# A change to a kernel

A Trainium2 kernel in Tile. Each change is traced through the code before it is run; then its result is given, and at the end why.

## The inputs

From the reference program:

~~~python
D_MODEL = 2048
BATCH = 1
SEQ = 256
DEPTH = 1
GLA_HEADS = 4
GLA_DK = D_MODEL // 8
GLA_DV = D_MODEL // 4
GLA_KEY_W = GLA_HEADS * GLA_DK
GLA_VAL_W = GLA_HEADS * GLA_DV
GLA_GATE_RANK = 16
GLA_GATE_TAU = 16.0
GLA_CHUNK = 64
CONV_CH = D_MODEL
CONV_WIDTH = 31
FFN_HIDDEN = (8 * D_MODEL + 3 * 256 - 1) // (3 * 256) * 256
RMS_EPS = 1e-6
LN_EPS = 1e-5
IN_SPLITS = (GLA_KEY_W, GLA_KEY_W, GLA_VAL_W, GLA_VAL_W, GLA_GATE_RANK, 2 * CONV_CH, 2 * D_MODEL)
IN_W = sum(IN_SPLITS)
kernel_name = 'hybrid_gla_conformer_conv_gated_merge'
_drawn_inputs = setup_inputs
def setup_inputs(seed: int = 0) -> dict:
    key = jax.random.key(seed)
    ks = jax.random.split(key, 19)
    L = DEPTH
    def nrm(k, shape, scale):
        return jax.random.normal(k, shape, jnp.float32) * scale
    return {
        'x': nrm(ks[0], (BATCH, SEQ, D_MODEL), 1.0),
        'norm_mix': 1.0 + nrm(ks[1], (L, D_MODEL), 0.02),
        'w_in': nrm(ks[2], (L, D_MODEL, IN_W), D_MODEL ** -0.5),
        'w_alpha2': nrm(ks[3], (L, GLA_GATE_RANK, GLA_KEY_W), GLA_GATE_RANK ** -0.5),
        'b_alpha2': nrm(ks[4], (L, GLA_KEY_W), 0.02),
        'gla_norm': 1.0 + nrm(ks[5], (L, GLA_VAL_W), 0.02),
        'w_o_gla': nrm(ks[6], (L, GLA_VAL_W, D_MODEL), GLA_VAL_W ** -0.5),
        'conv_w': nrm(ks[7], (L, CONV_WIDTH, CONV_CH), CONV_WIDTH ** -0.5),
        'conv_b': nrm(ks[8], (L, CONV_CH), 0.02),
        'conv_norm_g': 1.0 + nrm(ks[9], (L, CONV_CH), 0.02),
        'conv_norm_b': nrm(ks[10], (L, CONV_CH), 0.02),
        'w_pw2': nrm(ks[11], (L, CONV_CH, D_MODEL), CONV_CH ** -0.5),
        'b_pw2': nrm(ks[12], (L, D_MODEL), 0.02),
        'w_out': nrm(ks[13], (L, D_MODEL, D_MODEL), D_MODEL ** -0.5),
        'norm_ffn': 1.0 + nrm(ks[14], (L, D_MODEL), 0.02),
        'w_gate': nrm(ks[15], (L, D_MODEL, FFN_HIDDEN), D_MODEL ** -0.5),
        'w_up': nrm(ks[16], (L, D_MODEL, FFN_HIDDEN), D_MODEL ** -0.5),
        'w_down': nrm(ks[17], (L, FFN_HIDDEN, D_MODEL), FFN_HIDDEN ** -0.5),
        'norm_final': 1.0 + nrm(ks[18], (D_MODEL,), 0.02),
    }
def setup_inputs(seed=0):
    import zlib
    import numpy as np
    out = dict(_drawn_inputs(seed))
    spreads = {}
    factors = {'norm_mix': 3.376,
     'b_alpha2': 8.0,
     'gla_norm': 8.0,
     'conv_b': 16.455,
     'conv_norm_g': 56.408,
     'conv_norm_b': 62.876,
     'b_pw2': 42.136,
     'norm_ffn': 11.474,
     'norm_final': 8.073}
    for name, (base, spread) in spreads.items():
        noise = np.random.default_rng([zlib.crc32(name.encode()), seed]).standard_normal(out[name].shape)
        drawn = base * np.exp(spread * noise) if base else spread * noise
        out[name] = __import__('jax').numpy.asarray(drawn.astype(out[name].dtype))
    for name, factor in factors.items():
        out[name] = (out[name] * factor).astype(out[name].dtype)
    return out
~~~

## The kernel

This version passes the check below.

~~~python
from contextlib import ExitStack, nullcontext
from collections import deque
import concourse.bass as bass
from concourse import mybir
from concourse.masks import make_identity
from concourse._compat import with_exitstack
F32 = mybir.dt.float32
F32R = mybir.dt.float32r
AF = mybir.ActivationFunctionType
ALU = mybir.AluOpType
P = 128
T = 256
D = 2048
KT = D // P
HID = 5632
HT = HID // P
CW = 31
H = 4
NB = 512
Q0, K0, V0, R0, A0, U0, G0, GA0, GB0 = 0, 1024, 2048, 4096, 6144, 6160, 8208, 10256, 12304
P_MIX, P_CB, P_LG, P_LB, P_PB, P_GN, P_NF, P_BA = [i * 16 for i in range(8)]
LOOK = 4
RAW = 3
NA = 44
NPERS = 16
NF = 38
NX = 6
SEVEN = (2, 5, 7)
NS = 8
WARM = 10
BUD, BG, BO = 1.22, 0.95, 1.05
@with_exitstack
def trunk(ctx: ExitStack, tc, xT, par, convw, ws, wal2, nfin, out):
    nc = tc.nc
    cpool = ctx.enter_context(tc.tile_pool(name="cpool", bufs=1))
    pers = ctx.enter_context(tc.tile_pool(name="pers", bufs=NPERS))
    wpool = ctx.enter_context(tc.tile_pool(name="wpool", bufs=LOOK + 1))
    dpool = ctx.enter_context(tc.tile_pool(name="dpool", bufs=1, space=bass.MemoryType.DRAM))
    mx = ExitStack()
    apool = mx.enter_context(tc.tile_pool(name="apool", bufs=NA, reuse_waits="tile"))
    tpool = mx.enter_context(tc.tile_pool(name="tpool", bufs=8, reuse_waits="tile"))
    ffn = {}
    pacc = ctx.enter_context(tc.tile_pool(name="pacc", bufs=8, space=bass.MemoryType.PSUM))
    uid = [0]
    def nm(s):
        uid[0] += 1
        return f"{s}_{uid[0]}"
    def atile(shape, dt=F32, s="a"):
        if ffn:
            return ffn["f"].tile(shape, dt, tag="f", name=nm(s))
        return apool.tile(shape, dt, tag="a", name=nm(s))
    def ttile(s="t"):
        if ffn:
            return atile([P, T], F32, s)
        return tpool.tile([P, T], F32, tag="t", name=nm(s))
    def ptile(dt=F32, s="p"):
        return pers.tile([P, NB], dt, tag="p", name=nm(s))
    def misc(shape=(P, 512)):
        return pacc.tile(list(shape), F32, tag="acc", name=nm("m"))
    v, sc, pe = nc.vector, nc.scalar, nc.tensor
    pr = cpool.tile([P, 8 * 16], F32, tag="pr", name="pr")
    nc.scalar.dma_start(pr, par)
    ones = cpool.tile([P, P], F32, tag="ones", name="ones")
    v.memset(ones, 1.0 / D)
    onesh = cpool.tile([P, P], F32, tag="onesh", name="onesh")
    v.memset(onesh, 1.0 / 512)
    eps6 = cpool.tile([P, 1], F32, tag="eps6", name="eps6")
    v.memset(eps6, 1e-6)
    eps5 = cpool.tile([P, 1], F32, tag="eps5", name="eps5")
    v.memset(eps5, 1e-5)
    ident = cpool.tile([P, P], F32, tag="ident", name="ident")
    make_identity(nc, ident)
    warm = misc()
    for i in range(WARM):
        pe.matmul(warm[:, 0:P], lhsT=ones, rhs=ones, start=True, stop=True)
    cw = cpool.tile([P, KT, CW], F32, tag="cw", name="cw")
    wa = []
    alr = cpool.tile([16, T], F32, tag="alr", name="alr")
    rstd = cpool.tile([P, T], F32, tag="rstd", name="rstd")
    dummy = cpool.tile([P, 1], F32, tag="dummy", name="dummy")
    ss = cpool.tile([P, 2, 5], F32, tag="ss", name="ss")
    def pcol(off, i):
        return pr[:, off + i:off + i + 1]
    def split(dst, src):
        sc.copy(dst[:, 0:T], src)
        v.tensor_tensor(dst[:, T:2 * T], src, dst[:, 0:T].bitcast(F32), op=ALU.subtract)
    tick = [0]
    order = {}
    done = set()
    class Work:
        def __init__(self):
            self.steps, self.last = deque(), 0
        def add(self, cost, fn, delay=0):
            self.steps.append((cost, fn, delay))
        def mark(self, name):
            self.add(0.0, lambda: done.add(name))
        def ready(self):
            return self.steps and self.last + self.steps[0][2] <= tick[0]
        def step(self):
            cost, fn, _ = self.steps.popleft()
            with ExitStack() as es:
                for e in "vp":
                    if e in order:
                        es.enter_context(tc.issue_after(order[e]))
                fn()
            self.last = tick[0]
            return cost
        def drain(self, name):
            while name not in done:
                self.step()
    conv_w_, gla_w_ = Work(), Work()
    credit = [0.0]
    def pump(amount):
        tick[0] += 1
        credit[0] = min(credit[0] + amount, 3.0)
        while credit[0] > 0 and (gla_w_.ready() or conv_w_.ready()):
            q = gla_w_ if gla_w_.ready() else conv_w_
            credit[0] -= q.step()
    blocks = []
    def add_block(width, nk, form, xs, evac, before=None, budget=BUD):
        blocks.append(dict(width=width, nk=nk, form=form, xs=xs, evac=evac,
                           before=before, budget=budget))
    loads = []
    staged = {}
    nload = [0]
    raws = {}
    def load_next():
        i = nload[0]
        if i >= len(loads):
            half_ahead()
            return
        nload[0] += 1
        g, e, n, k, kp, width = loads[i]
        first = i < len(blocks[0]["chunks"])
        if 0 < i and first:
            x_load(k, kp)
        if first or e == 0:
            size = n if first else 2 * n
            raw = (atile([P, NB], s="raw") if kp == 1 else
                   wpool.tile([P, 4 * NB], F32, tag="raw", name=nm("raw"), bufs=RAW))
            with tc.issue_after(order["s"]) if "s" in order else nullcontext():
                d = nc.sync.dma_start(raw[:, 0:size], ws[g, :, e:e + size])
            raws["t"] = raw
            if i == 0:
                order["s"] = d.ins
        r0 = 0 if first else e
        r = raws["t"][:, r0:r0 + n]
        if i == 0:
            x_load(k, kp)
        hi, lo = (wpool.tile([P, kp, width], F32R, tag=t, name=nm(t)) for t in ("hi", "lo"))
        fl = lambda t: t.rearrange("p k n -> p (k n)")
        order["a"] = sc.copy(fl(hi), r).ins
        gs = [x_gain(j) for j in range(k, k + kp)] if first else []
        order["v"] = v.tensor_tensor(fl(lo), r, fl(hi).bitcast(F32), op=ALU.subtract).ins
        for x in gs:
            XU.append(atile([P, 2 * T], F32R, "xu"))
            with tc.issue_after(order["a"]), tc.issue_after(order["v"]):
                split(XU[-1], x)
        staged[i] = (hi, lo)
    def run_blocks():
        group = 0
        for b in blocks:
            b["first"] = len(loads)
            kp = 2 * NB // b["width"]
            b["chunks"] = [(k, kp) for k in range(0, b["nk"], kp)]
            if b is blocks[0]:
                b["chunks"] = [(k, 1) for k in range(NS)] + b["chunks"][NS // 2:]
            for k, kp in b["chunks"]:
                at = k * b["width"]
                loads.append((group + at // (4 * NB), at % (4 * NB), kp * b["width"], k, kp, b["width"]))
            group += b["nk"] * b["width"] // (4 * NB)
        for b in blocks:
            if b["before"]:
                b["before"]()
            nch = len(b["chunks"])
            nt = b["width"] // P if b["form"] != "A" else 2
            acc = {}
            def part(c, n):
                hi, lo = staged[b["first"] + c]
                if c == 0:
                    acc[n] = pacc.tile([P, NB], F32, tag="acc", name=nm("acc"))
                a = acc[n]
                k0, kp = b["chunks"][c]
                for kk in range(kp):
                    k = k0 + kk
                    st, en = k == 0, k == b["nk"] - 1
                    x = b["xs"]()[k]
                    if b["form"] == "A":
                        xh, xl = x[n] if isinstance(x, list) else (
                            x[:, i * T + n * P:i * T + (n + 1) * P] for i in range(2))
                        pe.matmul(a, lhsT=xh, rhs=hi[:, kk, :], start=st, stop=False)
                        pe.matmul(a, lhsT=xh, rhs=lo[:, kk, :], start=False, stop=False)
                        last = pe.matmul(a, lhsT=xl, rhs=hi[:, kk, :], start=False, stop=en)
                    else:
                        xh, xl = x[:, 0:T], x[:, T:2 * T]
                        wh = hi[:, kk, n * P:(n + 1) * P]
                        wl = lo[:, kk, n * P:(n + 1) * P]
                        if b["form"] == "M":
                            pe.matmul(a, lhsT=wh, rhs=x, start=st, stop=False)
                            last = pe.matmul(a[:, T:2 * T], lhsT=wl, rhs=xh, start=False, stop=en)
                        else:
                            a1 = a[:, 0:T]
                            pe.matmul(a1, lhsT=wh, rhs=xh, start=st, stop=False)
                            pe.matmul(a1, lhsT=wh, rhs=xl, start=False, stop=False)
                            last = pe.matmul(a1, lhsT=wl, rhs=xh, start=False, stop=en)
                order["p"] = last.ins
                if c == nch - 1:
                    b["evac"](n, acc.pop(n))
            for c in range(nch):
                while nload[0] + halves[0] <= b["first"] + c + LOOK:
                    load_next()
                for n in range(nt):
                    part(c, n)
                del staged[b["first"] + c]
                pump(b["budget"])
    def merged_sum(a, bias=None):
        t1 = ttile("ms")
        if bias is None:
            sc.copy(t1, a[:, 0:T])
        else:
            sc.activation(t1, a[:, 0:T], AF.Identity, bias=bias)
        t2 = ttile("mt")
        v.tensor_tensor(t2, a[:, T:2 * T], t1, op=ALU.add)
        return t2
    def rms_bcast(dst, acc_t, mat, eps):
        m = misc()
        pe.matmul(m[:, 0:T], lhsT=mat, rhs=acc_t, start=True, stop=True)
        s = ttile("rs")
        sc.activation(s, m[:, 0:T], AF.Sqrt, bias=eps)
        v.reciprocal(dst, s)
    xp = []
    XU = []
    X = []
    ssum = []
    def x_load(k0, kp):
        if k0 % 2 == 0:
            xp.append(atile([P, 2, T], s="x"))
        with tc.issue_after(order["s"]):
            d = nc.sync.dma_start(xp[-1][:, k0 % 2:k0 % 2 + kp, :], xT[:, k0:k0 + kp, :])
        order["s"] = d.ins
    def x_gain(k):
        g = ttile("xg")
        v.tensor_scalar(g, xp[k // 2][:, k % 2, :], pcol(P_MIX, k), None, op0=ALU.mult)
        return g
    def x_sq(i):
        def f():
            q = atile([P, 2, T], s="sq")
            sc.activation(q, xp[i], AF.Square)
            if ssum:
                o = atile([P, 2, T], s="ssum")
                v.tensor_tensor(o, ssum[-1], q, op=ALU.add)
                ssum.append(o)
            else:
                ssum.append(q)
        return f
    def x_fold():
        f = ttile("sf")
        v.tensor_tensor(f, ssum[-1][:, 0, :], ssum[-1][:, 1, :], op=ALU.add)
        ssum.append(f)
    def x_norm():
        for i in range(8):
            conv_w_.add(0.6, x_sq(i))
        conv_w_.add(0.4, x_fold)
        conv_w_.add(1.7, lambda: rms_bcast(rstd, ssum[-1], ones, eps6), 1)
        conv_w_.mark("rstd")
        with tc.issue_after(order["s"]):
            nc.sync.dma_start(cw, convw)
        for i in range(2):
            wa.append(atile([16, NB], s="wa"))
            nc.sync.dma_start(wa[i], wal2[:, i * NB:(i + 1) * NB])
        for k in range(KT):
            conv_w_.add(0.7, x_scaled(k))
        conv_w_.mark("x")
    def x_scaled(k):
        def f():
            s = ptile(F32R, "xs")
            t = ttile("xn")
            v.scalar_tensor_tensor(t, in0=xp[k // 2][:, k % 2, :], scalar=pcol(P_MIX, k), in1=rstd,
                                   op0=ALU.mult, op1=ALU.mult)
            split(s, t)
            X.append(s)
        return f
    U = {}
    YC = {}
    US = {}
    def u_tile(i):
        if i // 2 not in U:
            U[i // 2] = atile([P, 2, T], s="u")
        return U[i // 2][:, i % 2, :]
    NU = 2
    def val_evac(blk):
        def f(n, a):
            u = u_tile(4 * blk + n)
            sc.copy(u, a[:, 0:T])
            v.tensor_tensor(u, a[:, T:2 * T], u, op=ALU.add)
        return f
    def gate_evac(blk):
        def f(n, a):
            i = 4 * blk + n
            if blk == 0 and n == 0:
                conv_w_.drain("rstd")
            t = merged_sum(a)
            s = ttile("sg")
            if blk < NU:
                v.tensor_tensor(s, t, rstd, op=ALU.mult)
                sc.activation(s, s, AF.Sigmoid)
                v.tensor_tensor(s, s, rstd, op=ALU.mult)
            else:
                sc.activation(s, t, AF.Sigmoid)
            v.tensor_tensor(u_tile(i), u_tile(i), s, op=ALU.mult)
            if n % 2:
                conv(i // 2)
        return f
    def conv(p):
        def first(j):
            def f():
                if j == 0:
                    YC[p] = atile([P, 2, T], s="yc")
                i = 2 * p + j
                sc.activation(YC[p][:, j, :], u_tile(i), AF.Identity,
                              scale=cw[:, i, CW - 1:CW], bias=pcol(P_CB, i))
            return f
        def tap(d, j):
            def f():
                i = 2 * p + j
                y = YC[p][:, j, :]
                v.scalar_tensor_tensor(y[:, d:T], in0=u_tile(i)[:, 0:T - d],
                                       scalar=cw[:, i, CW - 1 - d:CW - d], in1=y[:, d:T],
                                       op0=ALU.mult, op1=ALU.add)
            return f
        conv_w_.add(0.0, first(0))
        conv_w_.add(0.0, first(1))
        for d in range(1, CW):
            for j in range(2):
                conv_w_.add(0.37, tap(d, j))
    def layernorm():
        tmp = {}
        mu = cpool.tile([P, T], F32, tag="mu", name="mu")
        rs = cpool.tile([P, T], F32, tag="lnrs", name="lnrs")
        def addup(src, i):
            def f():
                if i == 0:
                    return
                o = atile([P, 2, T], s="ls")
                v.tensor_tensor(o, tmp["s"] if i > 1 else src(0), src(i), op=ALU.add)
                tmp["s"] = o
            return f
        def fold():
            o = ttile("lf")
            v.tensor_tensor(o, tmp["s"][:, 0, :], tmp["s"][:, 1, :], op=ALU.add)
            tmp["f"] = o
        for i in range(8):
            conv_w_.add(0.6, addup(lambda j: YC[j], i))
        conv_w_.add(0.35, fold)
        def mean():
            m = misc()
            pe.matmul(m[:, 0:T], lhsT=ones, rhs=tmp["f"], start=True, stop=True)
            sc.copy(mu, m[:, 0:T])
        conv_w_.add(0, mean, 2)
        def center(i):
            def f():
                v.tensor_tensor(YC[i], YC[i], mu.unsqueeze(1).broadcast_to([P, 2, T]), op=ALU.subtract)
                q = atile([P, 2, T], s="lq")
                sc.activation(q, YC[i], AF.Square)
                tmp[i] = q
            return f
        for i in range(8):
            conv_w_.add(0.6, center(i))
            conv_w_.add(0.6, addup(lambda j: tmp[j], i))
        conv_w_.add(0.35, fold)
        conv_w_.add(1.7, lambda: rms_bcast(rs, tmp["f"], ones, eps5), 2)
        def scale(i):
            def f():
                v.tensor_tensor(YC[i], YC[i], rs.unsqueeze(1).broadcast_to([P, 2, T]), op=ALU.mult)
                for j in range(2):
                    t = 2 * i + j
                    s = ttile("us")
                    sc.activation(s, YC[i][:, j, :], AF.Silu, scale=pcol(P_LG, t), bias=pcol(P_LB, t))
                    US[t] = atile([P, 2 * T], F32R, "us")
                    split(US[t], s)
            return f
        for i in range(8):
            conv_w_.add(1.3, scale(i))
        conv_w_.mark("conv")
    QK = {}
    VT = {}
    SR = {}
    OG = {}
    def qk_evac(which, blk):
        def f_(n, a):
            h, j = (4 * blk + n) // 2, n % 2
            if j == 0:
                QK[which, h] = atile([P, 2, T], s=which)
            d = QK[which, h][:, j, :]
            f = 1.0 / 16 if which == "q" else 1.0
            sc.activation(d, a[:, 0:T], AF.Copy, scale=f)
            v.scalar_tensor_tensor(d, in0=a[:, T:2 * T], scalar=f, in1=d, op0=ALU.mult, op1=ALU.add)
        return f_
    def v_evac(h):
        def f(n, a):
            VT[h, n] = atile([P, NB], s="v")
            sc.copy(VT[h, n], a)
        return f
    def alr_evac(n, a):
        sc.copy(alr, a[0:16, 0:T])
    def pair_evac(store, fn, s, after=None):
        def mk(blk):
            def f(n, a):
                i = 4 * blk + n
                if i % 2 == 0:
                    store[i // 2] = atile([P, 2, T], s=s)
                sc.activation(store[i // 2][:, i % 2, :], merged_sum(a), fn)
                if after and n == 3:
                    after(blk)
            return f
        return mk
    ST = [dict() for _ in range(H)]
    def c4(t):
        return t.rearrange("p j (c s) -> p (j c) s", s=64)
    def gla_att(h):
        st = ST[h]
        def z():
            m = misc()
            st["m"] = m
            for j in range(2):
                i = 2 * h + j
                pe.matmul(m[:, j * T:(j + 1) * T], lhsT=wa[i // 4][:, i % 4 * P:(i % 4 + 1) * P],
                          rhs=alr, start=True, stop=True)
        def decay():
            mn = atile([P, 2, T], s="mn")
            ab = atile([P, 2, T], s="ab")
            m = st.pop("m")
            for j in range(2):
                i = 2 * h + j
                mj = m[:, j * T:(j + 1) * T]
                sc.activation(ab[:, j, :], mj, AF.Abs, bias=pcol(P_BA, i))
                v.tensor_scalar(mn[:, j, :], mj, pcol(P_BA, i), 0.0, op0=ALU.add, op1=ALU.min)
            sc.activation(ab, ab, AF.Exp, scale=-1.0)
            sc.activation(ab, ab, AF.Ln, bias=1.0)
            st.update(b=mn, ab=ab)
        def decay2():
            v.tensor_tensor(st["b"], st["b"], st.pop("ab"), op=ALU.subtract)
        def cum(d):
            def f():
                o = atile([P, 2, T], s="cs")
                a_, o_ = c4(st["b"]), c4(o)
                sc.copy(o_[:, :, 0:d], a_[:, :, 0:d])
                v.tensor_tensor(o_[:, :, d:64], a_[:, :, d:64], a_[:, :, 0:64 - d], op=ALU.add)
                st["b"] = o
            return f
        def keys():
            b = st.pop("b")
            eb = atile([P, 2, T], s="eb")
            sc.activation(eb, b, AF.Exp, scale=1.0 / 16)
            en = atile([P, 2, 2, 64], s="en")
            odd = b.rearrange("p j (c h s) -> p j c h s", h=2, s=64)[:, :, :, 1, :]
            for j in range(2):
                sc.activation(en[:, j], odd[:, j], AF.Exp, scale=-1.0 / 16)
            df = atile([P, 2, T], s="df")
            v.tensor_tensor(c4(df), c4(b)[:, :, 63:64].broadcast_to([P, 8, 64]), c4(b), op=ALU.subtract)
            st.update(eb=eb, en=en, df=df)
        def keys2():
            df = st.pop("df")
            dk = atile([P, 2, T], s="dk")
            sc.activation(dk, df, AF.Exp, scale=1.0 / 16)
            dq = atile([P, 2, 2, 64], s="dq")
            even = df.rearrange("p j (c h s) -> p j c h s", h=2, s=64)[:, :, :, 0, :]
            for j in range(2):
                sc.activation(dq[:, j], even[:, j], AF.Exp, scale=-1.0 / 16)
            st.update(dk=dk, dq=dq, qs=[], ks=[])
        def queries(j):
            def f():
                eb, q = (t[:, j, :].rearrange("p (c s) -> p c s", s=64) for t in (st["eb"], QK["q", h]))
                dq = st["dq"][:, j]
                a = atile([P, 6, 64], s="qs")
                v.tensor_tensor(a[:, 0:4:2, :], q[:, 0::2, :], dq, op=ALU.mult)
                v.tensor_tensor(a[:, 1:4:2, :], q[:, 1::2, :], eb[:, 1::2, :], op=ALU.mult)
                v.tensor_tensor(a[:, 4, :], q[:, 2, :], eb[:, 2, :], op=ALU.mult)
                v.tensor_scalar(a[:, 5, :], a[:, 3, :], eb[:, 2, 63:64], None, op0=ALU.mult)
                st["qs"].append(a)
            return f
        def prods(j):
            def f():
                eb, dk, k = (t[:, j, :].rearrange("p (c s) -> p c s", s=64)
                             for t in (st["eb"], st["dk"], QK["k", h]))
                en = st["en"][:, j]
                a = atile([P, 6, 64], s="ks")
                v.tensor_tensor(a[:, 0::4, :], k[:, 0::2, :], dk[:, 0::2, :], op=ALU.mult)
                v.tensor_tensor(a[:, 1::4, :], k[:, 1::2, :], en, op=ALU.mult)
                v.tensor_tensor(a[:, 3, :], k[:, 1, :], dk[:, 1, :], op=ALU.mult)
                v.tensor_scalar(a[:, 2, :], a[:, 0, :], eb[:, 1, 63:64], None, op0=ALU.mult)
                st["ks"].append(a)
            return f
        def att():
            m = misc()
            qs, ks = st.pop("qs"), st.pop("ks")
            for c, ko, qo in ((0, 0, 0), (1, 4, 2), (2, 2, 4)):
                for j in range(2):
                    pe.matmul(m[:, c * P:(c + 1) * P], lhsT=ks[j][:, ko:ko + 2, :],
                              rhs=qs[j][:, qo:qo + 2, :], start=j == 0, stop=j == 1)
            raw = atile([P, 3 * P], s="at")
            sc.copy(raw, m[:, 0:3 * P])
            two = raw[:, 0:2 * P].rearrange("p (a b) -> p a b", a=2)
            nc.gpsimd.affine_select(out=two, in_=two, pattern=[[0, 2], [1, P]], compare_op=ALU.is_ge,
                                    fill=0.0, base=0, channel_multiplier=-1)
            st["at"] = raw
            for x in ("eb", "en", "dk", "dq"):
                st.pop(x)
        gla_w_.add(0.0, z, 1)
        gla_w_.add(0.7, decay, 1)
        gla_w_.add(0.6, decay2, 1)
        for d in (1, 2, 4, 8, 16, 32):
            gla_w_.add(0.6, cum(d), 1)
        gla_w_.add(0.6, keys, 1)
        gla_w_.add(0.0, keys2, 1)
        gla_w_.add(0.7, queries(0), 1)
        gla_w_.add(0.7, queries(1), 1)
        gla_w_.add(0.7, prods(0), 1)
        gla_w_.add(0.7, prods(1), 1)
        gla_w_.add(0.0, att, 2)
    def gla_out(h):
        st = ST[h]
        def outp(pp):
            def f():
                at = st["at"]
                m = misc()
                for q in range(2):
                    e = 2 * pp + q
                    es = slice(e * P, (e + 1) * P)
                    o = m[:, q * T:(q + 1) * T]
                    pe.matmul(o[:, 0:P], lhsT=VT[h, 0][:, es], rhs=at[:, 0:P], start=True, stop=True)
                    pe.matmul(o[:, P:T], lhsT=VT[h, 0][:, es], rhs=at[:, 2 * P:3 * P], start=True, stop=False)
                    pe.matmul(o[:, P:T], lhsT=VT[h, 1][:, es], rhs=at[:, P:2 * P], start=False, stop=True)
                t = atile([P, 2, T], s="o")
                sc.copy(t.rearrange("p a b -> p (a b)"), m)
                q_ = atile([P, 2, T], s="oq")
                sc.activation(q_, t, AF.Square)
                st["o", pp], st["q", pp] = t, q_
            return f
        def add():
            s2 = atile([P, 2, T], s="os")
            v.tensor_tensor(s2, st.pop(("q", 0)), st.pop(("q", 1)), op=ALU.add)
            s1 = ttile("of")
            v.tensor_tensor(s1, s2[:, 0, :], s2[:, 1, :], op=ALU.add)
            st["s1"] = s1
        def norm():
            r = atile([P, T], s="orr")
            rms_bcast(r, st.pop("s1"), onesh, eps6)
            st["r"] = r
        gla_w_.add(0.0, outp(0), 2)
        gla_w_.add(0.0, outp(1), 1)
        gla_w_.add(1.0, add, 1)
        gla_w_.add(1.7, norm, 1)
    def gla_gate(h):
        st = ST[h]
        def gate(e):
            def f():
                i = 4 * h + e
                t = ttile("og")
                v.scalar_tensor_tensor(t, in0=st["o", e // 2][:, e % 2, :], scalar=pcol(P_GN, i),
                                       in1=SR[i // 2][:, i % 2, :], op0=ALU.mult, op1=ALU.mult)
                t2 = ttile("og2")
                v.tensor_tensor(t2, t, st["r"], op=ALU.mult)
                OG[i] = atile([P, 2 * T], F32R, "ogs")
                split(OG[i], t2)
            return f
        for e in range(4):
            gla_w_.add(1.0, gate(e), 1)
        gla_w_.mark(("gla", h))
    SGA, SGB = {}, {}
    MG = {}
    XR = {}
    H2 = {}
    Y2 = []
    HS = {}
    GT = {}
    HTK = {}
    sums = {}
    def o_evac(blk):
        def f(n, a):
            i = 4 * blk + n
            t = merged_sum(a)
            g = SGA[i // 2][:, i % 2, :]
            v.tensor_tensor(g, t, g, op=ALU.mult)
        return f
    def pw_evac(blk):
        def f(n, a):
            i = 4 * blk + n
            t = merged_sum(a, pcol(P_PB, i))
            u = ttile("mg")
            v.tensor_tensor(u, t, SGB[i // 2][:, i % 2, :], op=ALU.mult)
            w = ttile("mg2")
            v.tensor_tensor(w, u, SGA[i // 2][:, i % 2, :], op=ALU.add)
            MG[i] = ptile(F32R, "mgs")
            split(MG[i], w)
        return f
    def out_before(blk):
        def f():
            if blk == 0:
                mx.close()
                es = ctx.enter_context
                ffn["f"] = es(tc.tile_pool(name="fpool", bufs=NF, reuse_waits="tile"))
                ffn["x"] = es(tc.tile_pool(name="xpool", bufs=NX, reuse_waits="tile"))
            for i in range(2 * blk, 2 * blk + 2):
                XR[i] = atile([P, 2, T], s="xr")
                nc.sync.dma_start(XR[i], xT[:, 2 * i:2 * i + 2, :])
        return f
    def out_evac(blk):
        def f(n, a):
            i = 4 * blk + n
            t = merged_sum(a)
            if i % 2 == 0:
                H2[i // 2] = atile([P, 2, T], s="h2")
            h = H2[i // 2][:, i % 2, :]
            v.tensor_tensor(h, t, XR[i // 2][:, i % 2, :], op=ALU.add)
            if i % 2 == 0:
                YP[i // 2] = atile([P, 2, T], s="yp")
            y = YP[i // 2][:, i % 2, :]
            v.tensor_scalar(y, h, pcol(P_NF, i), None, op0=ALU.mult)
            s = atile([P, 2 * T], F32R, "y2s")
            split(s, y)
            Y2.append(s)
            if i % 2 == 1:
                token_sums(i // 2, YP.pop(i // 2))
                q = atile([P, 2, T], s="hq")
                sc.activation(q, H2[i // 2], AF.Square)
                if i > 1:
                    o = atile([P, 2, T], s="hss")
                    v.tensor_tensor(o, sums["h"], q, op=ALU.add)
                    q = o
                sums["h"] = q
            if i == 15:
                fo = ttile("hf")
                v.tensor_tensor(fo, sums["h"][:, 0, :], sums["h"][:, 1, :], op=ALU.add)
                sums["f"] = fo
        return f
    r2 = cpool.tile([P, 2], F32, tag="r2", name="r2")
    H0, H1 = slice(0, P), slice(P, T)
    YP, SY, DY = {}, {}, {}
    HSV, HSD = {}, {}
    kp = tc.keep_in_program_order
    def token_sums(p, y):
        if p in SEVEN:
            f = atile([P, 4, P], s="sf")
            v.tensor_tensor(f[:, 0], y[:, 0, H1], y[:, 1, H1], op=ALU.subtract)
            v.tensor_tensor(f[:, 1], f[:, 0], y[:, 0, H0], op=ALU.subtract)
            v.tensor_tensor(f[:, 2], y[:, 0, H0], y[:, 0, H1], op=ALU.subtract)
            v.tensor_tensor(f[:, 3], y[:, 1, H0], f[:, 1], op=ALU.add)
            SY[p] = [atile([P, 4, P], F32R, "sy") for _ in range(2)]
            hi, lo = SY[p]
        else:
            f = atile([P, 2, P], s="df")
            v.tensor_tensor(f, y[:, :, H0], y[:, :, H1], op=ALU.subtract)
            DY[p] = atile([P, 2, 2, P], F32R, "dy")
            hi, lo = DY[p][:, 0], DY[p][:, 1]
        sc.copy(hi, f)
        v.tensor_tensor(lo, f, hi.bitcast(F32), op=ALU.subtract)
    gu = [("gu", b, p, "S" if p in SEVEN else "P") for b in range(11) for p in range(8)]
    HORDER = [9, 10] + list(range(9))
    dn = [("dn", q, p, "D") for q in range(2) for p in range(22)]
    steps = gu + dn
    halves = [0]
    prepared = {}
    g0 = [0]
    vt = dict(d=0.0, p=0.0)
    def wsrc(i):
        what, b, p, _ = steps[i]
        if what == "gu":
            return [(g0[0] + 8 * b + 4 * n + p // 2, p % 2 * 2 * NB) for n in range(2)]
        k2 = 2 * HORDER[p // 2] + p % 2
        return [(g0[0] + 88 + 11 * (2 * b + n) + k2 // 2, k2 % 2 * 2 * NB) for n in range(2)]
    def wt(tag):
        return wpool.tile([P, 2, NB], F32R, tag=tag, name=nm(tag))
    def xt(s, dt=F32R):
        return ffn["x"].tile([P, 2, NB], dt, tag="x", name=nm(s))
    def cast(dst, src):
        kp(sc.copy(dst, src))
    def sub(dst, src, hi):
        kp(v.tensor_tensor(dst, src, hi.bitcast(F32), op=ALU.subtract))
    def step_ops(i):
        kind = steps[i][3]
        w = prepared[i] = {}
        def load():
            raw = w["raw"] = wpool.tile([P, 2, 2, NB], F32, tag="raw", name=nm("raw"), bufs=RAW)
            for n, (g, at) in enumerate(wsrc(i)):
                kp(nc.sync.dma_start(raw[:, n], ws[g, :, at:at + 2 * NB].rearrange("p (k n) -> p k n", k=2)))
        def hi_of(key, src, tile):
            def f():
                w[key] = [tile("hi"), None]
                cast(w[key][0], src())
            return f
        def lo_of(key, src, tile):
            def f():
                hi = w[key][0]
                w[key][1] = tile("lo")
                sub(w[key][1], src(), hi)
            return f
        r = lambda n: lambda: w["raw"][:, n]
        if kind != "S":
            return [(0, "s", 0, load)] + [op for h in range(2) for op in
                                          ((h, "a", 0, hi_of(h, r(h), wt)), (h, "d", 1.224, lo_of(h, r(h), wt)))]
        def t13():
            raw = w["raw"]
            t = w["t"] = xt("t13", F32)
            fl = raw.rearrange("p a k n -> p (a k) n")
            kp(v.tensor_tensor(t, fl[:, 0::3], raw[:, 1, 0:1].broadcast_to([P, 2, NB]), op=ALU.add))
        def t2():
            raw = w["raw"]
            kp(v.tensor_tensor(raw[:, 1, 0], w["t"][:, 1], raw[:, 0, 0], op=ALU.add))
        def t4():
            raw = w["raw"]
            kp(v.tensor_tensor(w["t"][:, 0], raw[:, 1, 0], raw[:, 0, 1], op=ALU.add))
        def hi4():
            t = w["t4"] = xt("t4")
            cast(t[:, 0], w["t"][:, 0])
        def lo4():
            sub(w["t4"][:, 1], w["t"][:, 0], w["t4"][:, 0])
            del w["t"]
        tt = lambda: w["t"]
        return [(0, "s", 0, load), (0, "a", 0, hi_of(0, r(0), wt)), (0, "d", 1.224, t13),
                (0, "a", 0, hi_of("t13", tt, xt)), (0, "d", 1.224, lo_of(0, r(0), wt)), (0, "d", 0.684, t2),
                (1, "a", 0, hi_of(1, r(1), wt)), (1, "d", 1.224, lo_of("t13", tt, xt)), (1, "d", 0.684, t4),
                (1, "a", 0, hi4), (1, "d", 1.224, lo_of(1, r(1), wt)), (1, "d", 0.684, lo4)]
    todo = deque()
    listed = [0]
    def fill():
        if len(todo) < 8 and listed[0] < len(steps):
            i = listed[0]
            listed[0] += 1
            todo.extend((2 * i + h, e, c, f) for h, e, c, f in step_ops(i))
    def next_prep(upto):
        fill()
        if not todo or todo[0][0] > upto:
            return False
        vector = False
        while todo and todo[0][0] <= upto and not (vector and todo[0][1] == "d"):
            _, e, cost, f = todo.popleft()
            f()
            vt["d"] += cost
            vector = vector or e == "d"
            fill()
        return True
    def half_ahead():
        while next_prep(halves[0]):
            pass
        halves[0] += 1
    def y_op(k, t):
        return [Y2[k][:, i * T + t * P:i * T + (t + 1) * P] for i in range(2)]
    def products(i):
        what, b, p, kind = steps[i]
        w = prepared[i]
        half = lambda key, j: [t[:, j] for t in w[key]]
        if what == "dn":
            hb = HORDER[p // 2]
            out = []
            for t in range(2):
                for n in range(2):
                    prs = []
                    for j in range(2):
                        jj = slice((p % 2 * 2 + j) * P, (p % 2 * 2 + j + 1) * P)
                        prs.append(([x[:, jj] for x in HSV[hb, t]], half(n, j)))
                    out.append(((t, n), prs))
            return out
        k0, k1 = 2 * p, 2 * p + 1
        if kind == "P":
            dd = [[DY[p][:, i, j] for i in range(2)] for j in range(2)]
            return [(2, [(y_op(k0 + j, 0), half(0, j)) for j in range(2)]),
                    (4, [(y_op(k0 + j, 1), half(0, j)) for j in range(2)]),
                    (5, [(y_op(k0 + j, 1), half(1, j)) for j in range(2)]),
                    (3, [(dd[j], half(1, j)) for j in range(2)])]
        s = [[t[:, j] for t in SY[p]] for j in range(4)]
        t4 = [w["t4"][:, 0], w["t4"][:, 1]]
        return [(1, [(y_op(k0, 0), half(0, 0))]),
                (6, [(s[1], half(1, 0))]),
                (7, [(s[2], half("t13", 1))]),
                (2, [(y_op(k1, 0), half(0, 1))]),
                (4, [(y_op(k1, 1), t4)]),
                (5, [(s[0], half("t13", 0))]),
                (3, [(s[3], half(1, 1))])]
    evac = deque()
    turns = deque()
    def pump_d():
        while vt["d"] < vt["p"]:
            if evac and evac[0][0] <= vt["d"]:
                _, cost, f = evac.popleft()
                vt["d"] += cost
                f()
            elif next_prep(2 * cur[0] + 4):
                pass
            elif evac and evac[0][0] <= vt["p"]:
                vt["d"] = max(vt["d"], evac[0][0])
            else:
                vt["d"] = vt["p"]
    cur = [0]
    def turn(ready, f):
        turns.append((ready, 0.45, f))
    def later(cost, f, wait=0.0):
        evac.append((vt["p"] + wait, cost, f))
    def gu_evac(blk):
        e = {}
        def new(key):
            e[key] = atile([P, NB], s=key)
            return e[key]
        tt = lambda dst, x, y, op=ALU.add: kp(v.tensor_tensor(dst, x, y, op=op))
        def silu(t, n):
            kp(sc.activation(t, t, AF.Silu, scale=r2[:, n:n + 1]))
        def b1(a):
            kp(sc.copy(new("s"), a))
        def b6(a):
            tt(new("u2"), a, e["s"])
        def b7(a):
            tt(new("u3"), a, e["u2"])
        def b2(a):
            tt(e["s"], a, e["s"])
            silu(e["s"], 0)
        def b4(a):
            tt(new("g"), a, e["u3"])
            silu(e["g"], 1)
        def b5(a):
            tt(e["u3"], a, e["u3"], ALU.subtract)
            tt(e["u2"], a, e["u2"], ALU.subtract)
        def gated(key, g, n):
            x = e[key]
            kp(v.scalar_tensor_tensor(x, in0=x, scalar=r2[:, n:n + 1], in1=e[g], op0=ALU.mult, op1=ALU.mult))
            back(blk, n, x)
        def b3(a):
            tt(e["u2"], a, e["u2"])
        def done_bank(b, a):
            if b == 1:
                b1(a)
            elif b == 5:
                later(1.4, lambda: b5(a))
            elif b == 3:
                later(0.7, lambda: b3(a))
                later(0.7, lambda: gated("u3", "g", 1))
                later(0.7, lambda: gated("u2", "s", 0))
            else:
                later(0.7, lambda: {6: b6, 7: b7, 2: b2, 4: b4}[b](a))
        return done_bank
    def back(blk, n, x):
        st = {}
        def t():
            m = misc()
            for j in range(4):
                kp(pe.transpose(m[:, j * P:(j + 1) * P], x[:, j * P:(j + 1) * P], ident))
            later(0.7, lambda: cut(m), 0.2)
        def cut(m):
            hi, lo = HSV[blk, n] = ptile(F32R, "hsh"), ptile(F32R, "hsl")
            cast(hi, m)
            sub(lo, m, hi)
            if blk not in HORDER[:2]:
                d = HSD[blk, n] = dpool.tile([2, P, NB], F32, tag=f"hs{blk}{n}", name=nm("hsd"))
                for z, q in enumerate((hi, lo)):
                    nc.gpsimd.dma_start(d[z], q.bitcast(F32))
        turn(vt["p"] + 4.0, t)
    def reload(blk):
        for n in range(2):
            if blk == 8:
                h = xt("hr")
                hi, lo = h[:, 0], h[:, 1]
            else:
                hi, lo = (atile([P, NB], F32R, "hr") for _ in range(2))
            for z, q in enumerate((hi, lo)):
                kp(nc.sync.dma_start(q.bitcast(F32), HSD[blk, n][z]))
            HSV[blk, n] = (hi, lo)
    def h2_norm():
        m = misc()
        for h in range(2):
            kp(pe.matmul(m[:, h:h + 1], lhsT=sums["f"][:, h * P:(h + 1) * P], rhs=ones[:, 0:1],
                         start=True, stop=True))
        s = cpool.tile([P, 2], F32, tag="r2s", name="r2s")
        kp(sc.activation(s, m[:, 0:2], AF.Sqrt, bias=eps6))
        later(0.2, lambda: kp(v.reciprocal(r2, s)), 0.5)
    def h2_turn(th, nb):
        def f():
            m = misc()
            for q in range(4):
                i = 4 * nb + q
                kp(pe.transpose(m[:, q * P:(q + 1) * P], H2[i // 2][:, i % 2, th * P:(th + 1) * P], ident))
            HTK[th, nb] = ptile(s="htk")
            kp(sc.copy(HTK[th, nb], m))
        return f
    NFT = {}
    def dn_evac(q):
        def add(t, nb, a, p0=0, p1=NB, c=None):
            h = HTK[t, nb]
            kp(v.tensor_tensor(h[:, p0:p1], a[:, p0:p1], h[:, p0:p1], op=ALU.add))
            sq = atile([P, NB], s="dq")
            c = nb if c is None else c
            kp(sc.activation(sq[:, p0:p1], h[:, p0:p1], AF.Square, accum_out=ss[:, t, c:c + 1]))
        def scaled(t, nb):
            h = HTK[t, nb]
            kp(v.tensor_tensor(h, h, NFT[nb], op=ALU.mult))
        def final(t, a):
            add(t, 3, a, 0, 256, 3)
            add(t, 3, a, 256, 512, 4)
            s1 = cpool.tile([P, 1], F32, tag=f"s1{t}", name=nm("s1"))
            kp(v.reduce_sum(s1, ss[:, t, :], axis=mybir.AxisListType.X))
            s2 = cpool.tile([P, 1], F32, tag=f"s2{t}", name=nm("s2"))
            kp(sc.activation(s2, s1, AF.Sqrt, scale=1.0 / D, bias=eps6))
            s3 = cpool.tile([P, 1], F32, tag=f"s3{t}", name=nm("s3"))
            kp(v.reciprocal(s3, s2))
            for m in (0, 1, 3, 2):
                o = atile([P, NB], s="fin")
                if m % 3:
                    kp(sc.mul(o, HTK[t, m], s3))
                elif m == 3:
                    kp(v.scalar_tensor_tensor(o, in0=HTK[t, 3], scalar=s3, in1=NFT[3], op0=ALU.mult,
                                              op1=ALU.mult))
                else:
                    kp(v.tensor_scalar(o, HTK[t, m], s3, None, op0=ALU.mult))
                kp(nc.sync.dma_start(out[t * P:(t + 1) * P, m * NB:(m + 1) * NB], o))
        def done_bank(b, a):
            t, n = b
            nb = 2 * q + n
            if nb == 3:
                later(1.5, lambda: final(t, a))
            else:
                later(0.7, lambda: add(t, nb, a))
                later(0.7, lambda: scaled(t, nb))
        return done_bank
    def run_ffn():
        for r, (f, c) in enumerate([(h2_norm, 0.25)] + [(h2_turn(th, nb), 0.45) for th in range(2) for nb in range(4)]):
            turns.append((14.0 + 2.5 * r, c, f))
        uses = {}
        for i, (what, b, p, kind) in enumerate(steps):
            for bank in ({"S": (1, 6, 7, 2, 4, 5, 3), "P": (2, 4, 5, 3)}.get(kind) or
                         [(t, n) for t in range(2) for n in range(2)]):
                uses.setdefault((what, b, bank), []).append(i)
        acc, evacs = {}, {}
        i = 0
        while i < len(steps):
            now = [i, i + 1] if i == len(steps) - 2 else [i]
            cur[0] = i
            while next_prep(2 * now[-1] + 1):
                pass
            what, b, p, kind = steps[i]
            if what == "dn" and b == 0:
                if p == 0:
                    for z in range(2):
                        nf = xt("nf", F32)
                        for y in range(2):
                            NFT[2 * z + y] = nf[:, y]
                            kp(nc.sync.dma_start(nf[:, y], nfin[(2 * z + y) * NB:(2 * z + y + 1) * NB]
                                                 .partition_broadcast(P)))
                    Y2.clear(), SY.clear(), DY.clear()
                if p < 9:
                    reload(HORDER[2 + p])
            if what == "dn" and (b, p) == (1, 4):
                kp(sc.activation(dummy, eps6, AF.Sqrt))
            if (what, b) not in evacs:
                evacs[what, b] = (gu_evac if what == "gu" else dn_evac)(b)
            groups = [products(j) for j in now]
            for z in range(len(groups[0])):
                while turns and turns[0][0] <= vt["p"]:
                    _, cost, f = turns.popleft()
                    vt["p"] += cost
                    f()
                for j, g in zip(now, groups):
                    bank, prs = g[z]
                    u = uses[what, b, bank]
                    if j == u[0]:
                        acc[bank] = misc()
                    a = acc[bank]
                    for q, ((xh, xl), (wh, wl)) in enumerate(prs):
                        st, en = j == u[0] and q == 0, j == u[-1] and q == len(prs) - 1
                        kp(pe.matmul(a, lhsT=xh, rhs=wh, start=st, stop=False))
                        kp(pe.matmul(a, lhsT=xh, rhs=wl, start=False, stop=False))
                        kp(pe.matmul(a, lhsT=xl, rhs=wh, start=False, stop=en))
                        vt["p"] += 0.682
                    if j == u[-1]:
                        evacs[what, b](bank, acc.pop(bank))
                pump_d()
            for j in now:
                del prepared[j]
            i += len(now)
        while evac:
            evac.popleft()[2]()
    xu = lambda: XU
    xx = lambda: X
    def b_scaled():
        conv_w_.drain("x")
        xp.clear()
        XU.clear()
        ssum.clear()
    for blk in range(4):
        src = xu if blk < NU else xx
        add_block(NB, KT, "M", src, val_evac(blk),
                  before=b_scaled if blk == NU else None, budget=0.0 if blk == 0 else BG)
        add_block(NB, KT, "M", src, gate_evac(blk),
                  before=x_norm if blk == 0 else None, budget=BG)
    add_block(P, KT, "S", xx, alr_evac)
    for blk in range(2):
        add_block(NB, KT, "M", xx, qk_evac("k", blk))
    for blk in range(2):
        add_block(NB, KT, "M", xx, qk_evac("q", blk))
    def att_all():
        for h in range(H):
            gla_att(h)
    for h in range(4):
        add_block(NB, KT, "A", xx, v_evac(h), before=att_all if h == 0 else None)
    rk = pair_evac(SR, AF.Silu, "sr", after=lambda h: (gla_out(h), gla_gate(h)))
    for blk in range(4):
        add_block(NB, KT, "M", xx, rk(blk))
    ga = pair_evac(SGA, AF.Sigmoid, "sga")
    for blk in range(4):
        add_block(NB, KT, "M", xx, ga(blk), before=layernorm if blk == 0 else None)
    gb = pair_evac(SGB, AF.Sigmoid, "sgb")
    for blk in range(4):
        add_block(NB, KT, "M", xx, gb(blk))
    for blk in range(4):
        add_block(NB, KT, "M", lambda: OG, o_evac(blk),
                  before=(lambda: gla_w_.drain(("gla", 3))) if blk == 0 else None, budget=BO)
    for blk in range(4):
        add_block(NB, KT, "M", lambda: US, pw_evac(blk),
                  before=(lambda: conv_w_.drain("conv")) if blk == 0 else None)
    for blk in range(4):
        add_block(NB, KT, "M", lambda: MG, out_evac(blk), before=out_before(blk))
    g0[0] = sum(b["nk"] * b["width"] for b in blocks) // (4 * NB)
    run_blocks()
    run_ffn()
def kernel(**inputs):
    import numpy as _np
    import concourse.bacc as _bacc
    import concourse.tile as _tile
    from concourse import mybir as _mybir
    from concourse.bass_utils import run_bass_kernel_spmd as _run
    a = {k: _np.asarray(w) for k, w in inputs.items()}
    cols = lambda w: w.reshape(-1, P).T
    par = _np.concatenate([cols(a[n][0]) for n in (
        "norm_mix", "conv_b", "conv_norm_g", "conv_norm_b", "b_pw2", "gla_norm", "norm_ffn", "b_alpha2")]
        + [cols(a["b_alpha2"][0])], axis=1)
    def pack(name, cols, width=NB):
        w = a[name][0]
        for c in cols:
            k = 4 * NB // width
            b = w[:, c:c + width].reshape(-1, k, P, width).transpose(0, 2, 1, 3)
            packed.append(b.reshape(-1, P, 4 * NB))
    def span(c, n):
        return range(c, c + n, NB)
    packed = []
    for c in range(0, D, NB):
        pack("w_in", (U0 + c, G0 + c))
    pack("w_in", (A0,), P)
    for c, n in ((K0, 1024), (Q0, 1024), (V0, D), (R0, D), (GA0, D), (GB0, D)):
        pack("w_in", span(c, n))
    for name in ("w_o_gla", "w_pw2", "w_out"):
        pack(name, span(0, D))
    for c in range(0, HID, NB):
        pack("w_gate", (c,))
        pack("w_up", (c,))
    pack("w_down", span(0, D))
    feeds = {
        "xT": a["x"][0].T.reshape(KT, P, T).transpose(1, 0, 2),
        "par": par,
        "convw": a["conv_w"][0].T.reshape(KT, P, CW).transpose(1, 0, 2),
        "weights": _np.concatenate(packed),
        "w_alpha2": a["w_alpha2"][0],
        "norm_final": a["norm_final"],
    }
    nc = _bacc.Bacc("TRN2", target_bir_lowering=False, num_devices=1)
    arrays, args = {}, []
    for name, w in feeds.items():
        w = _np.ascontiguousarray(w)
        arrays[f"in_{name}_dram"] = w
        args.append(nc.dram_tensor(f"in_{name}_dram", w.shape, _mybir.dt.from_np(w.dtype),
                                   kind="ExternalInput").ap())
    args.append(nc.dram_tensor("out_0_dram", (T, D), _mybir.dt.float32, kind="ExternalOutput").ap())
    with _tile.TileContext(nc) as tc:
        trunk(tc, *args)
    r = _run(nc, [arrays], core_ids=[0])
    return r.results[0]["out_0_dram"].reshape(1, T, D)
~~~

## The check

Each version is built for the chip and then run in the instruction-level simulator with its race detector on. The run must end, and the outputs must be finite and agree with the reference within bounds. A version can fail by a data race, a semaphore race, a deadlock, NaN or inf, wrong values, a read of memory that it has not written, or a refusal by the build. The simulator fills memory that was never written with NaN and refuses most reads of bytes that still belong to an earlier tile. Tile gives a tile its slot at its first write; tiles of one tag take their slots in the order in which the code first writes them, while other ready work may be reordered; a deadlock over slots is found when the kernel is built.

## Change 1, to the kernel above

~~~diff
--- before.py
+++ after.py
@@ -23,9 +23,9 @@
 RAW = 3
 NA = 44
 NPERS = 16
-NF = 38
-NX = 6
-SEVEN = (2, 5, 7)
+NF = 36
+NX = 7
+SEVEN = ((2, 7), (2, 4, 7))
 NS = 8
 WARM = 10
 BUD, BG, BO = 1.22, 0.95, 1.05
@@ -640,22 +640,25 @@
     HSV, HSD = {}, {}
     kp = tc.keep_in_program_order
     def token_sums(p, y):
-        if p in SEVEN:
+        kinds = [p in z for z in SEVEN]
+        parts = []
+        if any(kinds):
             f = atile([P, 4, P], s="sf")
             v.tensor_tensor(f[:, 0], y[:, 0, H1], y[:, 1, H1], op=ALU.subtract)
             v.tensor_tensor(f[:, 1], f[:, 0], y[:, 0, H0], op=ALU.subtract)
             v.tensor_tensor(f[:, 2], y[:, 0, H0], y[:, 0, H1], op=ALU.subtract)
             v.tensor_tensor(f[:, 3], y[:, 1, H0], f[:, 1], op=ALU.add)
             SY[p] = [atile([P, 4, P], F32R, "sy") for _ in range(2)]
-            hi, lo = SY[p]
-        else:
+            parts.append((f, *SY[p]))
+        if not all(kinds):
             f = atile([P, 2, P], s="df")
             v.tensor_tensor(f, y[:, :, H0], y[:, :, H1], op=ALU.subtract)
             DY[p] = atile([P, 2, 2, P], F32R, "dy")
-            hi, lo = DY[p][:, 0], DY[p][:, 1]
-        sc.copy(hi, f)
-        v.tensor_tensor(lo, f, hi.bitcast(F32), op=ALU.subtract)
-    gu = [("gu", b, p, "S" if p in SEVEN else "P") for b in range(11) for p in range(8)]
+            parts.append((f, DY[p][:, 0], DY[p][:, 1]))
+        for f, hi, lo in parts:
+            sc.copy(hi, f)
+            v.tensor_tensor(lo, f, hi.bitcast(F32), op=ALU.subtract)
+    gu = [("gu", b, p, "S" if p in SEVEN[b % 2] else "P") for b in range(11) for p in range(8)]
     HORDER = [9, 10] + list(range(9))
     dn = [("dn", q, p, "D") for q in range(2) for p in range(22)]
     steps = gu + dn
@@ -785,13 +788,14 @@
                 _, cost, f = evac.popleft()
                 vt["d"] += cost
                 f()
-            elif next_prep(2 * cur[0] + 4):
+            elif next_prep(2 * cur[0] + 4 + freed[0]):
                 pass
             elif evac and evac[0][0] <= vt["p"]:
                 vt["d"] = max(vt["d"], evac[0][0])
             else:
                 vt["d"] = vt["p"]
     cur = [0]
+    freed = [0]
     def turn(ready, f):
         turns.append((ready, 0.45, f))
     def later(cost, f, wait=0.0):
@@ -827,7 +831,7 @@
             tt(e["u2"], a, e["u2"])
         def done_bank(b, a):
             if b == 1:
-                b1(a)
+                later(0.0, lambda: b1(a))
             elif b == 5:
                 later(1.4, lambda: b5(a))
             elif b == 3:
@@ -951,7 +955,10 @@
             if (what, b) not in evacs:
                 evacs[what, b] = (gu_evac if what == "gu" else dn_evac)(b)
             groups = [products(j) for j in now]
+            freed[0] = 0
             for z in range(len(groups[0])):
+                if kind != "D":
+                    freed[0] = int(z >= (4 if kind == "S" else 2))
                 while turns and turns[0][0] <= vt["p"]:
                     _, cost, f = turns.popleft()
                     vt["p"] += cost
~~~

### Trace

1. The diff, hunk by hunk.
- Constants: `NF` 38 to 36 (fpool, tag "f"), `NX` 6 to 7 (xpool, tag "x"), `SEVEN` becomes one tuple for even and one for odd `b`.
- `token_sums`: a pair p may now build both `SY[p]` (two "f" tiles) and `DY[p]` (one "f" tile), plus scratch `f`. `gu` picks S or P by `SEVEN[b % 2]`.
- `pump_d`: the preparation limit grows by `freed[0]`, which touches the wpool "hi", "lo" and "raw" tags and tag "x".
- `done_bank`: `b1` is queued by `later` instead of run at once, so a PSUM bank is held longer.
- `run_ffn`: `freed[0]` is cleared per step and set at z >= 4 (S) or z >= 2 (P).

2. Space. An fpool slot holds [P,512] fp32, 2 KiB per partition; an xpool slot holds [P,2,512], 4 KiB. The change is -2·2 + 1·4 = 0 KiB. SBUF does not grow, so the constants cannot cause a space refusal.

3. Which tiles hold "f" slots? After `mx.close()`, `ffn` is non-empty, so every `atile` and every `ttile` in the out blocks takes tag "f", 36 slots. The long-lived ones are:
- `Y2`: one `atile([P, 2 * T], F32R, "y2s")` per i, 16 in all. They are read through `y_op` by every gu block, up to b = 10.
- `SY`: pairs in either tuple, {2, 4, 7}, two each, 6 in all. Both parities read 2 and 7, and odd b reads 4, up to b = 9 or 10.
- `DY`: pairs not in both tuples. Both contain 2 and 7, so 0, 1, 3, 4, 5, 6 build one each, 6 in all.
- `H2`: 8 tiles, last read by the transposes in `h2_turn`.
Sum: 16 + 6 + 6 + 8 = 36. The old tuple gave SY 6 and DY 5, so 35 of 38.

4. Does another "f" tile have to coexist with these 36? Run `out_evac` for i = 0 first: `ms`, `mt`, `h2`, `yp`, `y2s`, with XR[0] and XR[1] loaded by DMA. That is a handful of slots and flows freely. A middle trip, i = 8 (p = 4): before it there are 8 Y2, 2 SY, DY for 0, 1, 3 (3), 4 H2, one sums tile and XR[4], XR[5]: 20. Pair 4 then adds two SY and one DY with two scratch tiles, still well below 36.

5. The last trip, i = 15. Held before it: Y2[0..14] = 15; SY of 2 and 4 = 4; DY of 0, 1, 3, 4, 5, 6 = 6; H2[0..7] = 8, H2[7] having been taken at i = 14; the running `sums["h"]` = 1; YP[7], first written at i = 14 = 1; XR[7], loaded in `out_before(3)` and still to be read = 1. Total 36. The next first write is `t1 = ttile("ms")` in `merged_sum`, a 37th tile.
Which of the 36 can be released without it? XR[7] is last read by the add for i = 15, whose input `t` is `mt`, derived from `ms`. YP[7]'s second half is written from that same h. `sums["h"]` is read when `q` of pair 7 is added, which needs H2[7]'s second half. None is free before `ms`.

6. Could H2 or the operands be released early by reordering? H2[p] needs its `h2_turn` transposes. In `run_ffn` the turns list is `[(h2_norm, 0.25)] + [(h2_turn(th, nb), 0.45) ...]` and it is popped from the left, so the `h2_norm` matmul precedes every transpose, and all go through `kp = tc.keep_in_program_order`. The `h2_norm` matmul has `lhsT=sums["f"]...`, and `sums["f"]` is `hf`, made at i == 15 after `hss` of pair 7. So no H2 slot can return before i = 15 finishes. Y2, SY and DY wait for gu blocks 9 or 10, whose matmuls also follow `h2_norm`: each P step advances `vt["p"]` by 8·0.682 = 5.46, so `h2_norm`, ready at 14.0, is popped inside the first block.

7. Is the finding sensitive to the scratch count at i = 15? Even if every temporary were released, `fo = ttile("hf")` is first written after all of 16 Y2, 6 SY, 6 DY and 8 H2, in code order. That is 36 slots full, and `hf` is the 37th; the H2 tiles wait for `hf` through `h2_norm`. The cycle closes independently of scratch.

8. Cross-check with the passing numbers, to see whether the counting method disagrees with 38. Old state before i = 15: 15 + 4 + 5 + 8 + 1 + 1 + 1 = 35. Then `ms` and `mt` make 37. After the add, ms, mt and XR[7] return and leave 35 (16 Y2 now); `sf`, `sy`, `sy` reach 38. With `sf` and `yp` released it is 36, and `hq` and `hss` make 38. The old count peaks exactly at 38, so the method agrees and 38 had no spare slot.

9. Remaining places, briefly. `freed`: at P with z >= 2, `products` uses only `half(1, ...)`, so half 0's matmuls are already issued and a "hi" slot (5 buffers) may be reused for half 2·cur + 5; at S, z >= 4 leaves t4, t13 and half 1 only. That closes. `b1` deferred: `evac` is a FIFO and `b1` is appended before `b6`, so `new("s")` precedes its readers; the bank stays held by its read. Reading PSUM from ScalarE and VectorE is allowed by the Trainium skill's PSUM page. `DY[4]` and `SY[4]` both exist before `products` of either kind asks for them, since `parts` writes hi and lo for each. For xpool, an S step takes four tiles (t13, hi, lo, t4) against 7 slots, more than before.

10. Weighing. The fault met first is in slot allocation of tag "f": 36 slots, 36 tiles that all outlive `hf`, and at i = 15 already the `ms` tile cannot be placed. It depends on no timing, since the waiting order is fixed by data and by `kp`. Nothing else found ranks with it. The forecast is a slot deadlock, reported while the kernel is built.

Verdict before the run: it deadlocks (chance of passing: 4 in 100).

### Result

The version deadlocked.

~~~text
DeadlockException: Deadlock detected!
Tile raw_1757_9522 (needed by I-9523, InstDMACopy from kernel.py::689) is waiting for a slot of tag 'raw' of pool 'wpool' (bufs=3); all of that tag's slots are held by raw_1734_9418, raw_1745_9472, raw_1751_9490.
Tile ms_1721_9366 (needed by I-9367, InstTensorCopy from kernel.py::219) is waiting for a slot of tag 'f' of pool 'fpool' (bufs=36); all of that tag's slots are held by dy_1560_8625, dy_1571_8660, dy_1622_8898, dy_1663_9102, dy_1675_9141, dy_1713_9340, h2_1553_8603, h2_1564_8638, h2_1602_8835, h2_1615_8876, h2_1653_9073, h2_1668_9119, h2_1706_9318, h2_1718_9355, hss_1715_9345, sy_1609_8860, sy_1610_8861, sy_1660_9098, sy_1661_9099, xr_1679_9150, y2s_1555_8607, y2s_1558_8620, y2s_1566_8642, y2s_1569_8655, y2s_1604_8839, y2s_1607_8852, y2s_1617_8880, y2s_1620_8893, y2s_1655_9077, y2s_1658_9090,  [cut]
If the tiles on a line above must be live at the same time, raise bufs= for their tag or give some of them another tag.
  line 1076, in kernel: with _tile.TileContext(nc) as tc:
~~~

## Why change 1 failed

Another version passed the same check. Against the failing version:

~~~diff
--- before.py
+++ after.py
@@ -23,9 +23,9 @@
 RAW = 3
 NA = 44
 NPERS = 16
-NF = 36
-NX = 7
-SEVEN = ((2, 7), (2, 4, 7))
+NF = 38
+NX = 6
+SEVEN = [(7,)] + [(2, 7), (2, 4, 7)] * 5
 NS = 8
 WARM = 10
 BUD, BG, BO = 1.22, 0.95, 1.05
@@ -609,8 +609,9 @@
         def f(n, a):
             i = 4 * blk + n
             t = merged_sum(a)
-            if i % 2 == 0:
-                H2[i // 2] = atile([P, 2, T], s="h2")
+            if i % 4 == 0:
+                h2 = ffn["x"].tile([P, 4, T], F32, tag="x", name=nm("h2"))
+                H2[i // 2], H2[i // 2 + 1] = h2[:, 0:2], h2[:, 2:4]
             h = H2[i // 2][:, i % 2, :]
             v.tensor_tensor(h, t, XR[i // 2][:, i % 2, :], op=ALU.add)
             if i % 2 == 0:
@@ -640,9 +641,9 @@
     HSV, HSD = {}, {}
     kp = tc.keep_in_program_order
     def token_sums(p, y):
-        kinds = [p in z for z in SEVEN]
+        kinds = {k for w, _, q, k in gu if q == p}
         parts = []
-        if any(kinds):
+        if "S" in kinds:
             f = atile([P, 4, P], s="sf")
             v.tensor_tensor(f[:, 0], y[:, 0, H1], y[:, 1, H1], op=ALU.subtract)
             v.tensor_tensor(f[:, 1], f[:, 0], y[:, 0, H0], op=ALU.subtract)
@@ -650,7 +651,7 @@
             v.tensor_tensor(f[:, 3], y[:, 1, H0], f[:, 1], op=ALU.add)
             SY[p] = [atile([P, 4, P], F32R, "sy") for _ in range(2)]
             parts.append((f, *SY[p]))
-        if not all(kinds):
+        if "P" in kinds:
             f = atile([P, 2, P], s="df")
             v.tensor_tensor(f, y[:, :, H0], y[:, :, H1], op=ALU.subtract)
             DY[p] = atile([P, 2, 2, P], F32R, "dy")
@@ -658,7 +659,7 @@
         for f, hi, lo in parts:
             sc.copy(hi, f)
             v.tensor_tensor(lo, f, hi.bitcast(F32), op=ALU.subtract)
-    gu = [("gu", b, p, "S" if p in SEVEN[b % 2] else "P") for b in range(11) for p in range(8)]
+    gu = [("gu", b, p, "S" if p in SEVEN[b] else "P") for b in range(11) for p in range(8)]
     HORDER = [9, 10] + list(range(9))
     dn = [("dn", q, p, "D") for q in range(2) for p in range(22)]
     steps = gu + dn
@@ -925,7 +926,7 @@
         return done_bank
     def run_ffn():
         for r, (f, c) in enumerate([(h2_norm, 0.25)] + [(h2_turn(th, nb), 0.45) for th in range(2) for nb in range(4)]):
-            turns.append((14.0 + 2.5 * r, c, f))
+            turns.append((11.0 + 1.8 * r, c, f))
         uses = {}
         for i, (what, b, p, kind) in enumerate(steps):
             for bank in ({"S": (1, 6, 7, 2, 4, 5, 3), "P": (2, 4, 5, 3)}.get(kind) or
~~~

The message has `ms_1721_9366` waiting for a slot of tag 'f' with bufs=36. It is `t1 = ttile("ms")` in `merged_sum` at i = 15. The printed holders are six dy, eight h2, `hss_1715_9345`, four sy, one xr and ten y2s, 30 in all. The six cut off are likely five more y2s and `YP[7]`, which gives 15 + 4 + 6 + 8 + 1 + 1 + 1 = 36.

None can leave first. `H2` waits for `h2_turn`, queued behind `h2_norm`. That matmul reads `sums["f"]`, which is made only at i == 15. The gu products that read `Y2`, `SY` and `DY` come later too.

The change caused both sides: `NF` fell from 38 to 36, and building pair 4 in both kinds raised the DY count from 5 to 6. The passing kernel was protected by 38 slots, exactly its forced peak: 35 lasting tiles, plus `hq`, the old `hss` and the new one.

The raw line is likely a follow-on.

The repair moves `H2` into four tiles of tag "x" and restores `NF = 38`. Lasting "f" tiles fall to 16 + 6 + 7 = 29, so the cycle is cured. `SEVEN[b]`, with only `(7,)` in block 0, and the earlier turns likely let H2 leave "x" before S steps need it. The rule is the task's: a slot is given at first write.

On a chip. The build stops while the instructions are being ordered, so no program exists and nothing reaches a chip.

The trace in hindsight. The forecast was right. Step 5 decided it: 36 tiles held, and `ms` at i = 15 cannot be placed; the message names that same tile. Step 6 supplied the reason that no H2 slot returns.

Step 7 is false in one number: "`hf` is the 37th". `hf` reads the last `hss`, so 36 lasting tiles plus `hss` make 37 and `hf` is the 38th. Just before it, `hq` and two `hss` tiles would need 39. The correction strengthens the conclusion.

The other counts recompute as written, the 20 of step 4 and the 38 of step 8 included. The build stopped before step 9's `freed` and deferred `b1` could be tried; the repair shown leaves both in place, and that version passed.

To carry over. When a change cuts a pool's `bufs` or makes one more long-lived tile in it, count the tiles held at the last producing trip, temporaries included, and ask whether any holder's last reader itself waits for a tile not yet placed.
